# A change to a kernel

A Trainium2 kernel in Tile. Each change is traced through the code before it is run; then its result is given, and at the end why.

## The inputs

From the reference program:

~~~python
D_MODEL = 1024
BATCH = 1
SEQ = 256
DEPTH = 2
N_EVEN = (DEPTH + 1) // 2
N_ODD = DEPTH // 2
POOL_WINDOWS = (2, 4, 8, 16)
POOL_GROUPS = len(POOL_WINDOWS)
POOL_GROUP_DIM = D_MODEL // POOL_GROUPS
SSM_EXPAND = 2
SSM_D_INNER = SSM_EXPAND * D_MODEL
SSM_HEAD_DIM = 64
SSM_N_HEADS = SSM_D_INNER // SSM_HEAD_DIM
SSM_N_GROUPS = 8
SSM_HEADS_PER_GROUP = SSM_N_HEADS // SSM_N_GROUPS
SSM_D_STATE = 128
SSM_CONV = 4
SSM_CHUNK = 128
SSM_BC_DIM = SSM_N_GROUPS * SSM_D_STATE
SSM_CONV_DIM = SSM_D_INNER + 2 * SSM_BC_DIM
SSM_IN_DIM = SSM_D_INNER + SSM_CONV_DIM + SSM_N_HEADS
D_FF_DENSE = 2816
N_EXPERTS = 8
TOP_K = 2
D_FF_EXPERT = 3584
NORM_EPS = 1e-6
SSM_NORM_EPS = 1e-5
DT_MIN = 1e-3
DT_MAX = 1e-1
kernel_name = "hybrid_pool_ssd_moe_trunk"
_drawn_inputs = setup_inputs
def setup_inputs(seed: int = 0) -> dict:
    key = jax.random.key(seed)
    ks = jax.random.split(key, 32)
    f32 = jnp.float32
    def nrm(k, shape, fan_in):
        return jax.random.normal(k, shape, f32) * (fan_in ** -0.5)
    def gain(k, shape):
        return 1.0 + 0.1 * jax.random.normal(k, shape, f32)
    dt0 = jnp.exp(jax.random.uniform(ks[14], (N_ODD, SSM_N_HEADS), f32)
                  * (np.log(DT_MAX) - np.log(DT_MIN)) + np.log(DT_MIN))
    dt_bias = dt0 + jnp.log(-jnp.expm1(-dt0))
    return {
        "x": jax.random.normal(ks[0], (BATCH, SEQ, D_MODEL), f32),
        "pool_norm_w": gain(ks[1], (N_EVEN, D_MODEL)),
        "pool_w": nrm(ks[2], (N_EVEN, POOL_GROUPS, POOL_GROUP_DIM, POOL_GROUP_DIM), POOL_GROUP_DIM),
        "pool_scale": 0.5 + 0.05 * jax.random.normal(ks[3], (N_EVEN, D_MODEL), f32),
        "dense_norm_w": gain(ks[4], (N_EVEN, D_MODEL)),
        "dense_w_gate": nrm(ks[5], (N_EVEN, D_MODEL, D_FF_DENSE), D_MODEL),
        "dense_w_up": nrm(ks[6], (N_EVEN, D_MODEL, D_FF_DENSE), D_MODEL),
        "dense_w_down": nrm(ks[7], (N_EVEN, D_FF_DENSE, D_MODEL), D_FF_DENSE),
        "ssd_norm_w": gain(ks[8], (N_ODD, D_MODEL)),
        "ssd_w_in": nrm(ks[9], (N_ODD, D_MODEL, SSM_IN_DIM), D_MODEL),
        "ssd_conv_w": 0.5 * jax.random.normal(ks[10], (N_ODD, SSM_CONV, SSM_CONV_DIM), f32),
        "ssd_conv_b": 0.02 * jax.random.normal(ks[11], (N_ODD, SSM_CONV_DIM), f32),
        "ssd_dt_bias": dt_bias,
        "ssd_a_log": jnp.log(jax.random.uniform(ks[12], (N_ODD, SSM_N_HEADS), f32, 1.0, 16.0)),
        "ssd_d": gain(ks[13], (N_ODD, SSM_N_HEADS)),
        "ssd_gate_norm_w": gain(ks[15], (N_ODD, SSM_D_INNER)),
        "ssd_w_out": nrm(ks[16], (N_ODD, SSM_D_INNER, D_MODEL), SSM_D_INNER),
        "moe_norm_w": gain(ks[17], (N_ODD, D_MODEL)),
        "moe_w_router": nrm(ks[18], (N_ODD, D_MODEL, N_EXPERTS), D_MODEL),
        "moe_w_gate": nrm(ks[19], (N_ODD, N_EXPERTS, D_MODEL, D_FF_EXPERT), D_MODEL),
        "moe_w_up": nrm(ks[20], (N_ODD, N_EXPERTS, D_MODEL, D_FF_EXPERT), D_MODEL),
        "moe_w_down": nrm(ks[21], (N_ODD, N_EXPERTS, D_FF_EXPERT, D_MODEL), D_FF_EXPERT),
        "final_norm_w": gain(ks[22], (D_MODEL,)),
    }
def setup_inputs(seed=0):
    import zlib
    import numpy as np
    out = dict(_drawn_inputs(seed))
    spreads = {}
    factors = {}
    for name, (base, spread) in spreads.items():
        noise = np.random.default_rng([zlib.crc32(name.encode()), seed]).standard_normal(out[name].shape)
        drawn = base * np.exp(spread * noise) if base else spread * noise
        out[name] = __import__('jax').numpy.asarray(drawn.astype(out[name].dtype))
    for name, factor in factors.items():
        out[name] = (out[name] * factor).astype(out[name].dtype)
    return out
~~~

## The kernel

This version passes the check below. Parts that the changes do not touch are left out, as marked.

~~~python
from contextlib import ExitStack
import concourse.bass as bass
import concourse.tile as tile
from concourse import mybir
from concourse._compat import with_exitstack
F32 = mybir.dt.float32
F32R = mybir.dt.float32r
BF16 = mybir.dt.bfloat16
I32 = mybir.dt.int32
AF = mybir.ActivationFunctionType
ALU = mybir.AluOpType
AX = mybir.AxisListType
P = 128
D = 1024
T = 256
WINDOWS = (2, 4, 8, 16)
NFD = 11
NPAIR = 4
NE = 8
NFB = 7
NEG = -1e30
C_PN, C_GN, C_CB, C_CW, C_DTB, C_AL, C_MN, C_RT = 0, 8, 24, 56, 184, 185, 186, 194
C_ID = 258
C_IOTA, C_INV, C_TRI8 = C_ID + 128, C_ID + 256, C_ID + 260
NCOL = C_ID + 324
B_ID, B_NEG, B_TRI, B_ONE, B_SEL = 0, 128, 256, 384, 512
NBF = 544
NU = 17
NQ = 9
NQA = 15
NU2 = 5
NHT = 2
HALF = P // 2
NWARM = 12
NWARM2 = 3
class Stream:
    def __init__(self, nc, unit, chunks):
        self.nc, self.chunks = nc, chunks
        self.pools, self.of, self.cur, self.total, self.clock = [], {}, [], 0, 0
        self.add_pool(unit, NU)
        self.nd = self.ns = self.nu = 0
        self.raw, self.parts = {}, {}
        self.used = self.live = self.reserve = 0
        self.look, self.hold = 2, 1
    def add_pool(self, pool, n):
        self.pools.append((pool, [0] * n))
        self.total += n
    def get(self, shape, dt=F32):
        self.used += 1
        assert self.used <= self.total, "units"
        pool, times = min((p for p in self.pools if p[1]), key=lambda p: p[1][0])
        times.pop(0)
        t = pool.tile(shape, dt, tag="u", name="u")
        self.of[id(t)] = (t, times)
        return t
    def put(self, *tiles):
        for t in tiles:
            self.clock += 1
            self.of.pop(id(t))[1].append(self.clock)
            self.used -= 1
    def pump(self, to=1 << 30):
        while self.nd < min(len(self.chunks), to):
            if self.total - self.used <= max(0, self.look + self.hold - self.live) + 1 + self.reserve:
                break
            src, scale = self.chunks[self.nd]
            t = self.get([P, src.shape[-1]])
            self.nc.sync.dma_start(t, src)
            self.raw[self.nd] = t
            self.nd += 1
    def ahead(self, to):
        while self.ns < min(to, len(self.chunks)):
            i = self.ns
            src, scale = self.chunks[i]
            n = src.shape[-1]
            if i not in self.raw:
                self.pump(i + 1)
            raw = self.raw.pop(i)
            hi, lo = self.get([P, n], F32R), self.get([P, n], F32R)
            if i == 0:
                for h in range(2):
                    c = slice(h * D, (h + 1) * D)
                    self.nc.scalar.activation(hi[:, c], raw[:, c], AF.Copy)
                    if h == 0:
                        self.nc.vector.tensor_sub(lo[:, c], raw[:, c], hi.bitcast(F32)[:, c])
                self.rest = lambda: (self.nc.vector.tensor_sub(lo[:, D:], raw[:, D:], hi.bitcast(F32)[:, D:]),
                                     self.put(raw))
            elif scale is None:
                self.nc.scalar.activation(hi, raw, AF.Copy)
                self.nc.vector.tensor_sub(lo, raw, hi.bitcast(F32))
            else:
                for p, s in enumerate(range(0, n, D)):
                    c, w = slice(s, s + D), scale[p]
                    self.nc.scalar.activation(hi[:, c], raw[:, c], AF.Copy, scale=w)
                    self.nc.vector.scalar_tensor_tensor(lo[:, c], raw[:, c], w, hi.bitcast(F32)[:, c],
                                                        op0=ALU.mult, op1=ALU.subtract)
# ... lines 96 to 100 left out
            self.pump()
    def next(self, k, look=None):
        self.ahead(self.nu + 1 + (self.look if look is None else look))
        hi, lo = self.parts.pop(self.nu)
        self.cur.append((hi, lo))
        self.nu += 1
        return (hi.rearrange("p (k f) -> p k f", k=k), lo.rearrange("p (k f) -> p k f", k=k))
    def done(self, n=1):
        for _ in range(n):
            self.put(*self.cur.pop(0))
        self.live -= n
        self.pump()
@with_exitstack
def trunk_kernel(ctx, tc, x, cols, bands, cbf, rows, dskip, poolw, dgate, dup, ddown, wdt, wxbc, wz, wout,
                 mgate, mup, mdown, out, stop=None):
    nc = tc.nc
    cst = ctx.enter_context(tc.tile_pool(name="cst", bufs=1))
    unit = ctx.enter_context(tc.tile_pool(name="unit", bufs=NU))
    qp = ctx.enter_context(tc.tile_pool(name="qp", bufs=NQ))
    sm = ctx.enter_context(tc.tile_pool(name="sm", bufs=1))
    psA = ctx.enter_context(tc.tile_pool(name="psA", bufs=4, space=bass.MemoryType.PSUM))
    psB = ctx.enter_context(tc.tile_pool(name="psB", bufs=4, space=bass.MemoryType.PSUM))
    ctx.enter_context(tc.manual_schedule())
    mm, act, dve, pool = nc.tensor.matmul, nc.scalar.activation, nc.vector, nc.gpsimd
    def pa(shape=(P, 512), dt=F32):
        return psA.tile(list(shape), dt, tag="a", name="a")
    one_tag = []
    def pb(shape=(P, 512), dt=F32):
        if one_tag:
            return pa(shape, dt)
        return psB.tile(list(shape), dt, tag="b", name="b")
    def q(shape=(P, 512), dt=F32):
        return qp.tile(list(shape), dt, tag="q", name="q")
    small_n = [0]
    def small(shape, dt=F32, bufs=1):
        small_n[0] += 1
        return sm.tile(list(shape), dt, name=f"s{small_n[0]}")
    xs = cst.tile([P, 2, D], F32, name="xs")
    col = cst.tile([P, NCOL], F32, name="col")
    cb = cst.tile([P, NBF], BF16, name="cb")
    rowp = ctx.enter_context(tc.tile_pool(name="rowp", bufs=1))
    def row(i, eng=None, pool=None):
        t = (pool or rowp).tile([P, D], F32, tag="row", name="row")
        (eng or nc.scalar).dma_start(t, bass.AP(tensor=rows.tensor, offset=rows.offset + i * D,
                                                ap=[[0, P], [1, D]]))
        return t
    core_scope = ctx.enter_context(ExitStack())
    padp = core_scope.enter_context(tc.tile_pool(name="padp", bufs=1))
    qap = core_scope.enter_context(tc.tile_pool(name="qap", bufs=NQA))
    def qa(shape=(P, 512), dt=F32):
        return qap.tile(list(shape), dt, tag="qa", name="qa")
# ... lines 152 to 154 left out
    dsk = cst.tile([P, 32], F32, name="dsk")
    chunks = [(poolw, None)]
    order = []
    for f in range(NFD):
# ... lines 159 to 162 left out
    for j in range(NPAIR):
        bc, xx = [wxbc[8 + j], wxbc[12 + j]], [wxbc[2 * j], wxbc[2 * j + 1]]
        order += [wz[0], wz[1], wdt] + bc + xx if j == 0 else [wz[2 * j]] + bc + [wz[2 * j + 1]] + xx
    chunks += [(a, None) for a in order]
    for o in range(8):
        chunks.append((wout[o], [col[:, C_GN + 2 * o + e:C_GN + 2 * o + e + 1] for e in range(2)]))
    nbs = NE * NFB
    def gu(src, b):
        return [(src[b // NFB, b % NFB, h], None) for h in range(2)]
    chunks += gu(mgate, 0) + gu(mup, 0)
    for b in range(nbs):
        if b + 1 < nbs:
            chunks += gu(mgate, b + 1) + gu(mup, b + 1)
        chunks += gu(mdown, b)
    chunks[-12:] = chunks[-12:-10] + chunks[-8:-4] + chunks[-10:-8] + chunks[-4:]
    end = chunks.pop()[0]
    chunks += [(end[:, :D], None), (end[:, D:], None)]
    st = Stream(nc, unit, chunks)
    U, free = st.get, st.put
    ident = col[:, C_ID:C_ID + P]
    iota1 = col[:, C_IOTA:C_IOTA + P]
    eps6 = cst.tile([P, 1], F32, name="eps6")
    eps5 = cst.tile([P, 1], F32, name="eps5")
    dve.memset(eps6, 1e-6)
    dve.memset(eps5, 1e-5)
    def table(f):
        act(small([P, 1]), eps6, f)
    def mean_square(src, junk, parts, h, on_act=True):
        c = slice(h * 512, (h + 1) * 512)
        if on_act:
            act(junk[:, c], src[:, c], AF.Square, accum_out=parts[:, h:h + 1])
        else:
            dve.scalar_tensor_tensor(junk[:, c], src[:, c], 1.0, src[:, c], op0=ALU.mult, op1=ALU.mult,
                                     accum_out=parts[:, h:h + 1])
    def rstd(parts):
        s1, rs = small([P, 1]), small([P, 1])
        dve.tensor_add(s1, parts[:, 0:1], parts[:, 1:2])
        act(s1, s1, AF.Sqrt, scale=1.0 / D, bias=eps6)
        dve.reciprocal(rs, s1)
        return rs
    def hilo(hi, lo, src):
        act(hi, src, AF.Copy)
        dve.tensor_sub(lo, src, hi.bitcast(F32))
    def norm(t, w, junk, add):
        parts = small([P, 2])
        for h in range(2):
            add(t, h)
            mean_square(xs[:, t], junk, parts, h)
        rs = rstd(parts)
        for h in range(2):
            c = slice(h * 512, (h + 1) * 512)
            dve.scalar_tensor_tensor(junk[:, c], xs[:, t, c], rs, w[:, c], op0=ALU.mult, op1=ALU.mult)
    def norm_T(t, junk, th, tl):
        for kk in range(2):
            ps = pb((P, 4, P))
            for k in range(4):
                nc.tensor.transpose(ps[:, k], junk[:, (4 * kk + k) * P:(4 * kk + k + 1) * P], ident)
            d = (slice(None), slice(4 * kk, 4 * kk + 4), slice(t * P, (t + 1) * P))
            hilo(th[d], tl[d], ps)
    def wst(ps, wh, wl, f, xh, xl, ks):
        n = len(ks)
        c = slice(f * P, (f + 1) * P)
        for i, k in enumerate(ks):
            mm(ps, wh[:, k, c], xh[:, k], start=i == 0, stop=False)
            mm(ps, wh[:, k, c], xl[:, k], start=False, stop=False)
        for i, k in enumerate(ks):
            mm(ps, wl[:, k, c], xh[:, k], start=False, stop=i == n - 1)
    between = []
    def rows_mm(acc, tiles, start, stop, by_half=False):
        n = len(tiles)
        ops = []
        for i, (lh, ll, wh, wl) in enumerate(tiles):
            ops += [(lh, wh, start and i == 0, False), (ll, wh, False, False)]
        for i, (lh, ll, wh, wl) in enumerate(tiles):
            ops.append((lh, wl, False, stop and i == n - 1))
        for hs in ((0,), (1,)) if by_half else ((0, 1),):
            for a, w, first, last in ops:
                for h in hs:
# ... lines 241 to 243 left out
    def finish(src):
        for t in range(2):
            nc.sync.dma_start(out.rearrange("(t p) d -> p t d", p=P)[:, t], src[:, t])
    st.look = 4
# ... lines 248 to 269 left out
    def half(t, h):
        c = slice(h * 512, (h + 1) * 512)
        act(hh[:, t, c], xs[:, t, c], AF.Copy, scale=rs2[t])
        return lambda: dve.scalar_tensor_tensor(hl[:, t, c], xs[:, t, c], rs2[t], hh.bitcast(F32)[:, t, c],
                                                op0=ALU.mult, op1=ALU.subtract)
    def root(t):
        dve.tensor_add(sums[t], parts2[t][:, 0:1], parts2[t][:, 1:2])
        act(sums[t], sums[t], AF.Sqrt, scale=1.0 / D, bias=eps6)
# ... lines 278 to 295 left out
    for t in range(2):
        for g in range(4):
            for c in range(2):
                ch = slice((2 * g + c) * P, (2 * g + c + 1) * P)
                o = pps[g][c][:, t * P:]
                b = band[:, g, 256:384] if t else band[:, g, :256]
                mm(o, hh[:, t, ch], b, start=t == 0, stop=False)
                mm(o, hl[:, t, ch], b, start=False, stop=t == 1)
    pTs = []
    for g in range(4):
        ph, pl = q((P, 2, T), F32R), q((P, 2, T), F32R)
        for c in range(2):
            w = col[:, C_PN + 2 * g + c:C_PN + 2 * g + c + 1]
            act(ph[:, c], pps[g][c], AF.Copy, scale=w)
            dve.scalar_tensor_tensor(pl[:, c], pps[g][c], w, ph.bitcast(F32)[:, c], op0=ALU.mult, op1=ALU.subtract)
        pTs.append((ph, pl))
    st.rest()
    free(bandu, band, hh, hl)
    pwh, pwl = st.next(8, 0)
    th, tl = U([P, 8, T], F32R), U([P, 8, T], F32R)
    acc = [[pa(), pa()] for t in range(2)]
    for i in range(NWARM2):
        mm(acc[0][0], warm[:, :P], warm[:, 512:], start=True, stop=True)
    def pool_y(t):
        for g in range(4):
            o = acc[t][g // 2][:, (g % 2) * 256:(g % 2) * 256 + 256]
            ph, pl = pTs[g]
            for c in range(2):
                l = slice(t * P, (t + 1) * P)
                mm(o, ph[:, c, l], pwh[:, 2 * g + c], start=c == 0, stop=False)
                mm(o, ph[:, c, l], pwl[:, 2 * g + c], start=False, stop=False)
                mm(o, pl[:, c, l], pwh[:, 2 * g + c], start=False, stop=c == 1)
    def add_pool(t, h):
        s = slice(h * 512, (h + 1) * 512)
        y = qa()
        if t:
            dve.tensor_mul(y, acc[t][h], w_scale[:, s])
        else:
            for i in range(2):
                g = slice(i * 256, i * 256 + 256)
                dve.scalar_tensor_tensor(y[:, g], acc[t][h][:, g], col[:, C_INV + 2 * h + i:C_INV + 2 * h + i + 1],
                                         w_scale[:, h * 512 + i * 256:h * 512 + i * 256 + 256],
                                         op0=ALU.mult, op1=ALU.mult)
        dve.tensor_add(xs[:, t, s], xs[:, t, s], y)
    def add_acc(t, h):
        s = slice(h * 512, (h + 1) * 512)
        dve.tensor_add(xs[:, t, s], xs[:, t, s], acc[t][h])
# ... lines 343 to 354 left out
    def first_block(t):
        l = slice(t * P, (t + 1) * P)
        ps = pb((P, 2, 256))
        for i, (wh, wl) in enumerate(first):
            for k in range(8):
                a, b = th[:, k, l], tl[:, k, l]
                mm(ps[:, i], a, wh[:, k], start=k == 0, stop=False)
                mm(ps[:, i], a, wl[:, k], start=False, stop=False)
                mm(ps[:, i], b, wh[:, k], start=False, stop=k == 7)
        return ps
    def first_act(ps):
        sil = q((P, 256))
        act(sil, ps[:, 0], AF.Silu)
        dve.tensor_mul(sil, sil, ps[:, 1])
        return sil
    st.ahead(3)
    norm(1, w_dense, xn[:, 1], add_pool)
    table(AF.Silu)
    first = [st.next(8, 0), st.next(8, 0)]
    f0 = first_block(0)
    norm_T(1, xn[:, 1], th, tl)
# ... lines 376 to 380 left out
    acc = [[pa(), pa()] for t in range(2)]
    def down(f, parts, w=None, ts=(0, 1)):
        dh, dl = w or st.next(2)
        for t in ts:
            l = slice(t * P, (t + 1) * P)
            rows_mm(acc[t], [(parts[0][:, c, l], parts[1][:, c, l], dh[:, c], dl[:, c]) for c in range(2)],
                    f == 0, f == NFD - 1, f == NFD - 1)
        if w is None:
            st.done()
    parts = []
    st.look = 2
    for f in range(NFD):
# ... lines 393 to 397 left out
        if f:
            gps = pb((P, 2, T))
            wh, wl = st.next(8)
            for c in range(2):
                wst(gps[:, c], wh, wl, c, th, tl, range(8))
            st.done()
            sil = q((P, 2, T))
            act(sil, gps, AF.Silu)
            ups = pb((P, 2, T))
            wh, wl = st.next(8)
            for c in range(2):
                wst(ups[:, c], wh, wl, c, th, tl, range(8))
            st.done()
            if f == 1:
# ... lines 412 to 424 left out
    st.reserve = 2
    last = [st.next(2, 2), st.next(2, 1)]
    for i in range(2):
        down(NFD - 2 + i, parts[NFD - 2 + i], last[i], (0,))
# ... lines 429 to 437 left out
    norm_T(0, xn[:, 0], thz, tlz)
    st.ahead(st.nu + 2)
    down(NFD - 1, parts[NFD - 1], last[1], (1,))
    st.done(2)
    norm(1, w_ssd, xn[:, 1], add_acc)
    st.reserve, st.look = 2, 2
    th, tl = thz, tlz
    nega = cst.tile([P, 1], F32, name="nega")
    nc.scalar.dma_start(dsk, bass.AP(tensor=dskip.tensor, offset=dskip.offset, ap=[[0, P], [1, 32]]))
    acs3 = padp.tile([96, T], BF16, name="acs3")
    tmaj = padp.tile([P, 2, P], F32, name="tmaj")
    def dt_part():
        wh, wl = st.next(8)
        dps = pb((P, T))
        wst(dps, wh, wl, 0, th, tl, range(8))
        st.done()
        act(nega, col[:, C_AL:C_AL + 1], AF.Exp)
# ... lines 455 to 461 left out
        kc = small([P, 8])
        for i, k in enumerate(odd):
            pool.memset(kc[:, i:i + 1], 1.0 / k)
        pool.tensor_scalar(r, e, 2.0, None, op0=ALU.add)
# ... lines 466 to 503 left out
        ps = pa((P, 2, P))
        for c in range(2):
            nc.tensor.transpose(ps[:, c], stk[:, c * P:(c + 1) * P], ident)
        act(tmaj, ps, AF.Copy)
        yield
    def hb(what, c, j):
        o = what * 32 + 8 * j
        return tmaj[:, c, o:o + 8, None].to_broadcast([P, 8, 64])
    pads = [padp.tile([P, 2, T + 4], F32, name=f"pad{i}") for i in range(2)]
# ... lines 513 to 515 left out
    def xbc_chunk(ct0):
        wh, wl = st.next(8)
        ps = pb((P, 2, T))
        for c in range(2):
            wst(ps[:, c], wh, wl, c, th, tl, range(8))
        st.done()
        pad = pads[npad[0] % 2]
        npad[0] += 1
        act(pad[:, :, 4:], ps, AF.Copy)
        r = q((P, 2, T))
        w = [[col[:, C_CW + 4 * (ct0 + c) + k:C_CW + 4 * (ct0 + c) + k + 1] for k in range(4)] for c in range(2)]
# ... lines 527 to 533 left out
        return r
    def z_tile(zps, t, i, wh, wl):
        l = slice(t * P, (t + 1) * P)
        for k in range(4):
            mm(zps[t], th[:, 4 * i + k, l], wh[:, k], start=i == 0 and k == 0, stop=False)
            mm(zps[t], tl[:, 4 * i + k, l], wh[:, k], start=False, stop=False)
        for k in range(4):
            mm(zps[t], th[:, 4 * i + k, l], wl[:, k], start=False, stop=i == 1 and k == 3)
    def z_chunk(zps, i):
        wh, wl = st.next(4)
        for t in range(2):
            z_tile(zps, t, i, wh, wl)
        st.done()
    yT = {}
    ssq = cst.tile([P, 2, NPAIR], F32, name="ssq")
    def core(j, B, C, X, sz):
# ... lines 550 to 552 left out
        bt = qa((P, 2, P))
        act(bt, bps, AF.Copy)
        xt = []
        def x_tokens(c):
            ps = pa((P, 2, 2, P))
            for i in range(2):
                for s in range(2):
                    nc.tensor.transpose(ps[:, i, s], X[i][:, s, c * P:(c + 1) * P], ident)
            xt.append(qa((P, 8, 64)))
            act(xt[c].rearrange("p h d -> p (h d)"), ps.rearrange("p i s d -> p (i s d)"), AF.Copy)
        x_tokens(0)
        yield
# ... lines 565 to 579 left out
        W = {}
# ... lines 581 to 599 left out
        S = qa((P, 2, 256))
        act(S, sps, AF.Copy)
        def diag(c):
            yps = pa((P, 8, 64))
            for h in range(8):
                mm(yps[:, h], W[h // 4, c][:, h % 4], xdt[c][:, h], start=True, stop=True)
            return yps
        def gated(c, eng):
            yf = xd[c].rearrange("p h d -> p (h d)")
            eng.tensor_mul(yf, yf, sz[c])
            return lambda: act(sz[c], yf, AF.Square, accum_out=ssq[:, c, j:j + 1])
# ... lines 611 to 626 left out
        if j % 2 == 0:
            yT[j // 2] = (U([P, 8, T], F32R), U([P, 8, T], F32R))
        yh, yl = yT[j // 2]
        for t in range(2):
            ps = pa((P, 4, P))
            for k in range(4):
                nc.tensor.transpose(ps[:, k], xd[t].rearrange("p h d -> p (h d)")[:, k * P:(k + 1) * P], ident)
            d = (slice(None), slice(4 * (j % 2), 4 * (j % 2) + 4), slice(t * P, (t + 1) * P))
            hilo(yh[d], yl[d], ps)
        square()
    cores = {}
    def step(*js):
        for j in js:
            if j in cores:
                next(cores[j], None)
    for j in range(NPAIR):
        zps = [pb(), pb()]
        if j == 0:
            zw = [st.next(4, 1), st.next(4, 0)]
            for i in range(2):
                z_tile(zps, 0, i, *zw[i])
# ... lines 648 to 653 left out
            dtg = dt_part()
            next(dtg)
        else:
            z_chunk(zps, 0)
            if j == 1:
                next(dtg)
            step(j - 2)
        B = xbc_chunk(16 + 2 * j)
        if j == 0:
            next(dtg)
        step(j - 2, j - 1)
        C = xbc_chunk(24 + 2 * j)
        if j == 1:
            next(dtg)
        step(j - 1)
        if j:
# ... lines 670 to 676 left out
        X = []
        for i in range(2):
            X.append(xbc_chunk(4 * j + 2 * i))
            act(X[i], X[i], AF.Silu)
            if j == 0:
                next(dtg)
            step(j - 1)
        cores[j] = core(j, B, C, X, sz)
# ... lines 685 to 688 left out
    def add_out(t, h):
        s = slice(h * 512, (h + 1) * 512)
        dve.scalar_tensor_tensor(xs[:, t, s], acc[t][h], rgr[:, t:t + 1], xs[:, t, s], op0=ALU.mult, op1=ALU.add)
    def route_x(t, h):
        s = slice(h * 512, (h + 1) * 512)
        xw = q()
        pool.tensor_mul(xw, xs[:, t, s], w_moe[:, s])
        act(hnh[:, t, s], xw, AF.Copy)
        return lambda eng: eng.tensor_sub(hnl[:, t, s], xw, hnh.bitcast(F32)[:, t, s])
    def route_T(t):
        xT = [q((P, 4, P)), q((P, 4, P))]
        for kk in range(2):
            ps = pa((P, 4, P))
            for k in range(4):
                nc.tensor.transpose(ps[:, k], xs[:, t, (4 * kk + k) * P:(4 * kk + k + 1) * P], ident)
            (act(xT[kk], ps, AF.Copy) if kk else dve.tensor_copy(xT[kk], ps))
        return xT
    def route_l(t, xT):
        lps = pa((P, 8))
        def part(k):
            return lambda: mm(lps, xT[k // 4][:, k % 4], rtw[:, k], start=k == 0, stop=k == 7)
        return lps, [part(k) for k in range(8)]
    def out_proj(o, w=None, ts=(0, 1), by_half=False):
        wh, wl = w or st.next(2)
        yh, yl = yT[o // 4]
        k = [(2 * o + e) % 8 for e in range(2)]
        for t in ts:
            l = slice(t * P, (t + 1) * P)
            rows_mm(acc[t], [(yh[:, k[e], l], yl[:, k[e], l], wh[:, e], wl[:, e]) for e in range(2)],
                    o == 0, o == 7, by_half)
        if w is None:
            st.done()
    tri8 = col[:, C_TRI8:C_TRI8 + 64].rearrange("p (a e) -> p a e", a=8)
    cgt, ceq = q((P, 2, 8, 8)), q((P, 2, 8, 8))
    rank = small([P, 2, 8])
    sel = selb = small([P, 2, 8], BF16)
    def choose(t):
        other = lg[:, t, None, :].to_broadcast([P, 8, 8])
        own = lg[:, t, :, None].to_broadcast([P, 8, 8])
        dve.tensor_tensor(cgt[:, t], other, own, op=ALU.is_gt)
        dve.tensor_tensor(ceq[:, t], other, own, op=ALU.is_equal)
        dve.tensor_mul(ceq[:, t], ceq[:, t], tri8)
        dve.tensor_add(cgt[:, t], cgt[:, t], ceq[:, t])
        dve.tensor_reduce(rank[:, t], cgt[:, t], axis=AX.X, op=ALU.add)
        dve.tensor_scalar(selb[:, t], rank[:, t], 1.5, None, op0=ALU.is_lt)
    st.reserve, st.look = 2, 2
    acc = [[pb(), pb()] for t in range(2)]
    for o in range(6):
        out_proj(o)
        step(*([NPAIR - 2, NPAIR - 1] if o < 2 else [NPAIR - 1]))
        if o == 3:
            free(*yT[0])
    step(NPAIR - 1)
    core_scope.close()
    unit2 = ctx.enter_context(tc.tile_pool(name="unit2", bufs=NU2))
    htp = ctx.enter_context(tc.tile_pool(name="htp", bufs=NHT))
    st.add_pool(unit2, NU2)
    def U2(shape, dt=F32):
        return unit2.tile(shape, dt, tag="u", name="u")
    table(AF.Sqrt)
    rg, rgr = small([P, 2]), small([P, 2])
    dve.tensor_reduce(rg, ssq, axis=AX.X, op=ALU.add)
    act(rg, rg, AF.Sqrt, scale=1.0 / 2048, bias=eps5)
    dve.reciprocal(rgr, rg)
    last = [st.next(2, 2), st.next(2, 1)]
    hnh, hnl = U([P, 2, D], F32R), U([P, 2, D], F32R)
    for i in range(2):
        out_proj(6 + i, last[i], (0,))
    sq2 = [small([P, 2]) for t in range(2)]
    junk = [q(), q()]
    for h in range(2):
        add_out(0, h)
        act(junk[0], xs[:, 0, h * 512:(h + 1) * 512], AF.Square, accum_out=sq2[0][:, h:h + 1])
    rs2 = [rstd(sq2[0])]
    out_proj(6, last[0], (1,))
    xT = route_T(0)
    lps0, parts = route_l(0, xT)
    between += parts
    out_proj(7, last[1], (1,), True)
    for h in range(2):
        route_x(0, h)(dve)
    dve.tensor_copy(lg[:, 0], lps0)
    for h in range(2):
        add_out(1, h)
        act(junk[1], xs[:, 1, h * 512:(h + 1) * 512], AF.Square, accum_out=sq2[1][:, h:h + 1])
    free(*yT[1])
    st.hold = 2
    st.done(2)
    if stop == "ssd":
        return finish(xs)
    xT = route_T(1)
    lps1, parts = route_l(1, xT)
    for p in parts:
        p()
    for low in [route_x(1, h) for h in range(2)]:
        low(pool)
    wps = pb()
    def keep_warm(n):
        for i in range(n):
            mm(wps, cb[:, B_ID:B_ID + P], cb[:, :512], start=True, stop=True)
# ... lines 789 to 802 left out
    pos1 = cst.tile([P, 2, 8], F32, name="pos1")
    dve.tensor_mul(pos1, pps, sel)
    nh, pos_o, pos_e = small([P, 8]), cst.tile([P, 2, 8], F32, name="pos_o"), cst.tile([P, 2, 8], F32, name="pos_e")
# ... lines 806 to 809 left out
    few = cst.tile([P, 8], F32, name="few")
    dve.tensor_scalar(few, cps, HALF + 0.5, None, op0=ALU.is_lt)
    many = cst.tile([P, 8], I32, name="many")
    dve.tensor_scalar(many, cps, HALF + 0.5, None, op0=ALU.is_gt)
    shift = cst.tile([P, P], F32R, name="shift")
    pool.memset(shift.bitcast(F32)[:, HALF:], 0.0)
    pool.tensor_copy(shift[:, :HALF], ident[:, HALF:])
    comb = cst.tile([P, 2, 8, 2], F32, name="comb")
    flag = cst.tile([P, 1], I32, name="flag")
    def combine():
        top, den, ex = small([P, 2]), small([P, 2]), small([P, 2, 8])
        for t in range(2):
            dve.tensor_scalar(lg[:, t], lg[:, t], rs2[t], None, op0=ALU.mult)
            pool.tensor_copy(comb[:, t, :, 1], rs2[t].to_broadcast([P, 8]))
        dve.tensor_reduce(top, lg, axis=AX.X, op=ALU.max)
        dve.tensor_sub(ex, lg, top[:, :, None].to_broadcast([P, 2, 8]))
        act(ex, ex, AF.Exp)
        dve.tensor_mul(ex, ex, sel)
        dve.tensor_reduce(den, ex, axis=AX.X, op=ALU.add)
        dve.reciprocal(den, den)
        dve.tensor_mul(comb[:, :, :, 0], ex, den[:, :, None].to_broadcast([P, 2, 8]))
        cmx = small([P, 1])
        dve.tensor_reduce(cmx, cps, axis=AX.X, op=ALU.max)
        dve.tensor_scalar(flag, cmx, 128.5, None, op0=ALU.is_gt)
# ... lines 834 to 836 left out
    def gather(e0, pos, alloc=U):
        pr = Pair()
        pr.D = q((P, 2, 2, P), F32R)
        Dp = pr.D.rearrange("p t e (s a) -> p t e s a", a=2)
        for a in range(2):
            dve.tensor_tensor(Dp[:, :, :, :, a], iota1[:, None, None, :HALF].to_broadcast([P, 2, 2, HALF]),
                              pos[a][:, :, e0:e0 + 2, None].to_broadcast([P, 2, 2, HALF]), op=ALU.is_equal)
        pr.x = [alloc([P, 8, 2, P], F32R) for e in range(2)]
        Dv = pr.D.rearrange("p t e s -> p t (e s)")
        if e0 == 0 and pos[2] is pos1:
            keep_warm(3)
        yield pr
        for kk in range(4):
            ph, pl = pa((P, 2, T)), pb((P, 2, T))
            for src, ps in ((hnh, ph), (hnl, pl)):
                for k in range(2):
                    c = slice((2 * kk + k) * P, (2 * kk + k + 1) * P)
                    for t in range(2):
                        mm(ps[:, k], src[:, t, c], Dv[:, t], start=t == 0, stop=t == 1)
            for e in range(2):
                s = slice(e * P, (e + 1) * P)
                act(pr.x[e][:, 2 * kk:2 * kk + 2, 0], ph[:, :, s], AF.Copy)
            for e in range(2):
                s = slice(e * P, (e + 1) * P)
                dve.tensor_copy(pr.x[e][:, 2 * kk:2 * kk + 2, 1], pl[:, :, s])
            if kk == 0:
                plain = q((P, 2, 2, P))
                dve.tensor_tensor(plain, iota1[:, None, None, :].to_broadcast([P, 2, 2, P]),
                                  pos[2][:, :, e0:e0 + 2, None].to_broadcast([P, 2, 2, P]), op=ALU.is_equal)
            yield pr
        ps = pb((P, 2, 2))
        for e in range(2):
            for i, one_hot in enumerate((pr.D.bitcast(F32), plain)):
                for t in range(2):
                    mm(ps[:, e, i:i + 1], one_hot[:, t, e], comb[:, t, e0 + e, i:i + 1], start=t == 0, stop=t == 1)
        pr.g = small([P, 2, 2])
        dve.tensor_copy(pr.g, ps)
        yield pr
    def transposed_slots(pr, e, dt=None):
        ps = pb((P, 2, P))
        for t in range(2):
            nc.tensor.transpose(ps[:, t], pr.D.bitcast(F32)[:, t, e], ident)
        dt = dt or sm.tile([P, 2, P], F32R, tag="dt", name="dt", bufs=2)
        act(dt, ps, AF.Copy)
        return dt
    def scatter_part(dt, yh, yl, t, h):
        ps = pa() if h else pb()
        mm(ps, dt[:, t], yh[h], start=True, stop=False)
        mm(ps, dt[:, t], yl[h], start=False, stop=True)
        s = slice(h * 512, (h + 1) * 512)
        dve.tensor_add(xs[:, t, s], xs[:, t, s], ps)
    def scatter(dt, yh, yl):
        for t in range(2):
            for h in range(2):
                scatter_part(dt, yh, yl, t, h)
    def gate_out(acc, g, y=None):
        y = y or [q(dt=F32R) for _ in range(4)]
        yh, yl = y[:2], y[2:]
        for h in range(2):
            act(yh[h], acc[h], AF.Copy, scale=g)
            dve.scalar_tensor_tensor(yl[h], acc[h], g, yh[h].bitcast(F32), op0=ALU.mult, op1=ALU.subtract)
        return yh, yl
    todo = []
    def either(e, large, small):
        ready = todo[:]
        todo.clear()
        def products(ops):
            for o in ops:
                mm(*o[:3], start=o[3], stop=o[4], skip_group_check=True)
        def fold(m, low, ps):
            mm(ps, m, low, start=False, stop=True, skip_group_check=True)
        with tc.If(many_r[e] > 0) as branch:
            n = len(large) - 4
            products(large[:n])
            for f, m, low, ps, _ in ready:
                if f != e:
                    fold(m, low, ps)
            products(large[n:])
        with branch.Else():
            n = len(small) - 4
            products(small[:n])
            for f, m, low, ps, _ in ready:
                fold(m, low, ps)
            products(small[n:])
        for t in ready:
            t[-1]()
    shifts = {}
    def later(e, ps, then):
        low = q(dt=F32R)
        act(low, ps, AF.Copy)
        todo.append((e, shifts.get(e, shift), low, ps, then))
    def gmm(ps, b):
        e = b // NFB
        x = pair[e // 2].x[e % 2]
        large, small = [], []
        for i, (wh, wl) in enumerate([st.next(4) for i in range(2)]):
            ends = [], []
            for k in range(4):
                kk, first, last = 4 * i + k, i == 0 and k == 0, i == 1 and k == 3
                both = x[:, kk].rearrange("p a s -> p (a s)")[:, ::2]
                large += [(ps, x[:, kk, 0], wh[:, k], first, False), (ps, x[:, kk, 1], wh[:, k], False, False)]
                ends[0].append((ps, x[:, kk, 0], wl[:, k], False, last))
                small.append((ps, both, wh[:, k], first, False))
                ends[1].append((ps, both, wl[:, k], False, last))
            large += ends[0]
            small += ends[1]
        if b == 1:
            either(e, large[:12], small[:8])
            either(e, large[12:], small[8:])
        else:
            either(e, large, small)
        st.done(2)
    pair = {}
    pr = None
    gen = gather(0, (pos_e, pos_o, pos1))
    for _ in range(5):
        pair[0] = next(gen)
    many_r = []
    def load_flag():
        e = len(many_r)
        many_r.append(nc.values_load(many[0:1, e:e + 1], engines=(mybir.EngineType.PE,), min_val=0, max_val=1,
                                     skip_runtime_bounds_check_because="a comparison's result"))
    load_flag()
    st.ahead(st.nu + 2)
    def gate(b):
        ps, sil, e = pa(), q(), b // NFB
        gmm(ps, b)
        def then():
            if b == 0:
                next(gen)
            act(sil, ps, AF.Silu, scale=pair[e // 2].g[:, e % 2, 1:2])
            if b == nbs - 1:
                table(AF.Sqrt)
        later(e, ps, then)
        return sil
    def up(b, sil):
        ps, e = pa(), b // NFB
        gmm(ps, b)
        later(e, ps, lambda: dve.scalar_tensor_tensor(sil, ps, pair[e // 2].g[:, e % 2, 1:2], sil,
                                                      op0=ALU.mult, op1=ALU.mult))
        return sil
    def Tr(h):
        ps = pb((P, 4, P))
        for k in range(4):
            nc.tensor.transpose(ps[:, k], h[:, k * P:(k + 1) * P], ident)
        hx = htp.tile([P, 4, P, 2], F32R, tag="ht", name="ht")
        hilo(hx[:, :, :, 0], hx[:, :, :, 1], ps)
        return hx
    def down_part(b, acc, hx, tiles):
        first, last = b % NFB == 0, b % NFB == NFB - 1
        large, small = [], []
        for ks, (dh, dl) in zip(tiles, [st.next(len(ks)) for ks in tiles]):
            ends = [], []
            for i, k in enumerate(ks):
                both = hx[:, k].rearrange("p s a -> p (s a)")[:, :P]
                for h in range(2):
                    c = slice(h * 512, (h + 1) * 512)
                    s, z = first and k == 0, last and k == 3
                    large.append((acc[h], hx[:, k, :, 0], dh[:, i, c], s, False))
                    small.append((acc[h], both, dh[:, i, c], s, False))
                    ends[0].append((acc[h], hx[:, k, :, 0], dl[:, i, c], False, z))
                    ends[1].append((acc[h], both, dl[:, i, c], False, z))
                for h in range(2):
                    large.append((acc[h], hx[:, k, :, 1], dh[:, i, slice(h * 512, (h + 1) * 512)], False, False))
            large += ends[0]
            small += ends[1]
        if len(tiles) == 1 and len(tiles[0]) == 1:
            large.sort(key=lambda o: o[0] is acc[1])
            small.sort(key=lambda o: o[0] is acc[1])
        either(b // NFB, large, small)
        st.done(len(tiles))
    both = ((0, 1), (2, 3))
    st.reserve = 0
    sil = gate(0)
    combine()
    h = up(0, sil)
    pend = gen = acc = None
    for b in range(nbs - 3):
        e, fb = b // NFB, b % NFB
        if e % 2 == 0 and fb == NFB - 4 and e + 2 < NE:
            st.reserve = 2
        if fb == NFB - 2 and e + 1 < NE:
            shifts[e + 1] = q((P, P), F32R)
            act(shifts[e + 1], shift, AF.Copy, scale=few[:, e + 1:e + 2])
        if fb == 2 and e + 1 < NE:
            load_flag()
        if b == 4:
            more = nc.values_load(flag[0:1, 0:1], min_val=0, max_val=1,
                                  skip_runtime_bounds_check_because="a comparison's result")
        sil = gate(b + 1)
        hx = Tr(h)
        if pend is not None:
            scatter(*pend)
            pend = None
        if e % 2 == 1 and fb == 0 and e + 1 < NE:
            gen = gather(e + 1, (pos_e, pos_o, pos1))
            st.reserve = 0
        if gen is not None:
            pair[e // 2 + 1] = next(gen)
            if fb == NFB - 2:
                gen = None
        h = up(b + 1, sil)
        if (b + 1) % NFB == NFB - 1:
            free(pair[e // 2].x[e % 2])
        if fb == 0:
            acc = [pb(), pb()]
            shifts.clear()
        pr = pair[e // 2]
        if fb == NFB - 1:
            dt = transposed_slots(pr, e % 2)
        down_part(b, acc, hx, both)
        if fb == NFB - 1:
            pend = (dt,) + gate_out(acc, pr.g[:, e % 2, 0:1])
    hT = []
    sil = gate(nbs - 2)
    hT.append(Tr(h))
    h = up(nbs - 2, sil)
    sil = gate(nbs - 1)
    h2 = up(nbs - 1, sil)
    hT.append(Tr(h))
    free(pr.x[1])
    dt = transposed_slots(pr, 1)
    down_part(nbs - 3, acc, hT[0], both)
    down_part(nbs - 2, acc, hT[1], both[:1])
    hT.append(Tr(h2))
    down_part(nbs - 2, acc, hT[1], both[1:])
    down_part(nbs - 1, acc, hT[2], both[:1])
    for k in both[1]:
        down_part(nbs - 1, acc, hT[2], ((k,),))
    assert st.nu == len(chunks)
    y = [U([P, 2, 512], F32R) for h in range(2)]
    scatter(dt, *gate_out(acc, pr.g[:, 1, 0:1], [y[h][:, i] for i in range(2) for h in range(2)]))
    one_tag.append(1)
    with tc.If(more > 0):
        pos2 = [small([P, 2, 8]) for a in range(3)]
        dve.tensor_scalar(pos2[2], pos1, -128.0, None, op0=ALU.add)
        dve.tensor_scalar(pos2[1], pos2[2], 0.5, None, op0=ALU.mult)
        dve.tensor_scalar(pos2[0], pos2[1], 0.5, None, op0=ALU.add)
        for e in range(NE):
            if e % 2 == 0:
                for pr2 in gather(e, pos2, U2):
                    pass
            acc2 = [pa(), pa()]
            for fb in range(NFB):
                pss = []
                for src in (mgate, mup):
                    ps = pa()
                    for i in range(2):
                        w = U2([P, 4, 512])
                        nc.sync.dma_start(w.rearrange("p k f -> p (k f)"), src[e, fb, i])
                        for k in range(4):
                            kk = 4 * i + k
                            mm(ps, pr2.x[e % 2].bitcast(F32)[:, kk, 0], w[:, k], start=kk == 0, stop=False)
                            mm(ps, pr2.x[e % 2].bitcast(F32)[:, kk, 1], w[:, k], start=False, stop=kk == 7)
                    pss.append(ps)
                h, g = q(), pr2.g[:, e % 2, 1:2]
                act(h, pss[0], AF.Silu, scale=g)
                dve.scalar_tensor_tensor(h, pss[1], g, h, op0=ALU.mult, op1=ALU.mult)
                ps = pb((P, 4, P))
                for k in range(4):
                    nc.tensor.transpose(ps[:, k], h[:, k * P:(k + 1) * P], ident)
                hT = q((P, 4, P))
                act(hT, ps, AF.Copy)
                for i in range(2):
                    w = U2([P, 2, D])
                    nc.sync.dma_start(w.rearrange("p k f -> p (k f)"), mdown[e, fb, i])
                    for k in range(2):
                        kk = 2 * i + k
                        for hf in range(2):
                            mm(acc2[hf], hT[:, kk], w[:, k, hf * 512:(hf + 1) * 512],
                               start=fb == 0 and kk == 0, stop=fb == NFB - 1 and kk == 3)
            dt2 = transposed_slots(pr2, e % 2, q((P, 2, P), F32R))
            scatter(dt2, *gate_out(acc2, pr2.g[:, e % 2, 0:1]))
    one_tag.clear()
    table(AF.Sqrt)
    ov = out.rearrange("(t p) d -> p t d", p=P)
    o = U([P, 2, D])
    jk = U([P, 2, D])
    sq = [small([P, 2]) for t in range(2)]
    def final(t, h):
        mean_square(xs[:, t], jk[:, t], sq[t], h)
        if t:
            s = slice(h * 512, (h + 1) * 512)
            pool.tensor_mul(o[:, 1, s], xs[:, 1, s], w_fin[:, s])
    sums, rs = [small([P, 1]) for t in range(2)], [small([P, 1]) for t in range(2)]
    def root(t):
        dve.tensor_add(sums[t], sq[t][:, 0:1], sq[t][:, 1:2])
        act(sums[t], sums[t], AF.Sqrt, scale=1.0 / D, bias=eps6)
    final(0, 0)
    final(0, 1)
    final(1, 0)
    root(0)
    final(1, 1)
    dve.reciprocal(rs[0], sums[0])
    for h in range(2):
        s = slice(h * 512, (h + 1) * 512)
        dve.scalar_tensor_tensor(o[:, 0, s], xs[:, 0, s], rs[0], w_fin[:, s], op0=ALU.mult, op1=ALU.mult)
        nc.sync.dma_start(ov[:, 0, s], o[:, 0, s])
        if h == 0:
            root(1)
            dve.reciprocal(rs[1], sums[1])
    for h in range(2):
        s = slice(h * 512, (h + 1) * 512)
        act(o[:, 1, s], o[:, 1, s], AF.Copy, scale=rs[1])
        nc.sync.dma_start(ov[:, 1, s], o[:, 1, s])
def _columns(v, n):
    return v.reshape(n, P).T
def layout(np, inputs):
    f32 = np.float32
    a = {k: np.asarray(v) for k, v in inputs.items()}
    r = {}
    r["x"] = a["x"].reshape(T, D)
    inv = np.ones((P, 4), f32)
    band = np.zeros((P, 4, 272), f32)
    tt = np.arange(P)[:, None]
    for g, w in enumerate(WINDOWS):
        to = np.arange(T)[None, :]
        cnt = np.minimum(to + 1, w)
        full = (to >= w - 1)
        m = ((tt <= to) & (tt > to - w)).astype(f32) - np.where(tt == to, cnt, 0)
# ... lines 1157 to 1165 left out
    r["cols"] = np.concatenate([
# ... lines 1167 to 1171 left out
        ident, iota1, inv, tri8], axis=1)
    bf = mybir.dt.np(BF16) if hasattr(mybir.dt, "np") else None
    if bf is None:
        import ml_dtypes
# ... lines 1176 to 1185 left out
    def kf(w, n):
        return w.reshape(8, P, n, 256).transpose(2, 1, 0, 3).reshape(n, P, 2048)
    def kd(w, n):
        return w.reshape(n, 2, P, D).transpose(0, 2, 1, 3).reshape(n, P, 2048)
# ... lines 1190 to 1202 left out
_INS = ["x", "cols", "bands", "cbf", "rows", "dskip", "poolw", "dgate", "dup", "ddown", "wdt", "wxbc", "wz", "wout",
        "mgate", "mup", "mdown"]
def kernel(**inputs):
# ... lines 1206 to 1211 left out
    for name in _INS:
        v = np.ascontiguousarray(arrays[name])
        feed[f"in_{name}"] = v
        args.append(nc.dram_tensor(f"in_{name}", v.shape, mybir.dt.from_np(v.dtype), kind="ExternalInput").ap())
    args.append(nc.dram_tensor("out_0", (T, D), F32, kind="ExternalOutput").ap())
    with tile.TileContext(nc) as tc:
        trunk_kernel(tc, *args)
    r = run_bass_kernel_spmd(nc, [feed], core_ids=[0])
    return np.asarray(r.results[0]["out_0"]).reshape(1, T, D)
~~~

## The check

Each version is built for the chip and then run in the instruction-level simulator with its race detector on. The run must end, and the outputs must be finite and agree with the reference within bounds. A version can fail by a data race, a semaphore race, a deadlock, NaN or inf, wrong values, a read of memory that it has not written, or a refusal by the build. The simulator fills memory that was never written with NaN and refuses most reads of bytes that still belong to an earlier tile. Tile gives a tile its slot at its first write; tiles of one tag take their slots in the order in which the code first writes them, while other ready work may be reordered; a deadlock over slots is found when the kernel is built.

## Change 1, to the kernel above

~~~diff
--- before.py
+++ after.py
@@ -744,7 +744,7 @@
     htp = ctx.enter_context(tc.tile_pool(name="htp", bufs=NHT))
     st.add_pool(unit2, NU2)
     def U2(shape, dt=F32):
-        return unit2.tile(shape, dt, tag="u", name="u")
+        return unit.tile(shape, dt, tag="u", name="u")
     table(AF.Sqrt)
     rg, rgr = small([P, 2]), small([P, 2])
     dve.tensor_reduce(rg, ssq, axis=AX.X, op=ALU.add)
@@ -929,7 +929,13 @@
         e = b // NFB
         x = pair[e // 2].x[e % 2]
         large, small = [], []
-        for i, (wh, wl) in enumerate([st.next(4) for i in range(2)]):
+        halves = [st.next(4) for i in range(1 if b == 1 else 2)]
+        for i in range(2):
+            if i == len(halves):
+                either(e, large, small)
+                large, small = [], []
+                halves.append(st.next(4))
+            wh, wl = halves[i]
             ends = [], []
             for k in range(4):
                 kk, first, last = 4 * i + k, i == 0 and k == 0, i == 1 and k == 3
@@ -940,17 +946,15 @@
                 ends[1].append((ps, both, wl[:, k], False, last))
             large += ends[0]
             small += ends[1]
-        if b == 1:
-            either(e, large[:12], small[:8])
-            either(e, large[12:], small[8:])
-        else:
-            either(e, large, small)
+        either(e, large, small)
         st.done(2)
     pair = {}
     pr = None
     gen = gather(0, (pos_e, pos_o, pos1))
-    for _ in range(5):
-        pair[0] = next(gen)
+    pair[0] = next(gen)
+    combine()
+    for _ in range(4):
+        next(gen)
     many_r = []
     def load_flag():
         e = len(many_r)
@@ -962,8 +966,6 @@
         ps, sil, e = pa(), q(), b // NFB
         gmm(ps, b)
         def then():
-            if b == 0:
-                next(gen)
             act(sil, ps, AF.Silu, scale=pair[e // 2].g[:, e % 2, 1:2])
             if b == nbs - 1:
                 table(AF.Sqrt)
@@ -1008,7 +1010,7 @@
     both = ((0, 1), (2, 3))
     st.reserve = 0
     sil = gate(0)
-    combine()
+    next(gen)
     h = up(0, sil)
     pend = gen = acc = None
     for b in range(nbs - 3):
@@ -1061,11 +1063,6 @@
     hT.append(Tr(h2))
     down_part(nbs - 2, acc, hT[1], both[1:])
     down_part(nbs - 1, acc, hT[2], both[:1])
-    for k in both[1]:
-        down_part(nbs - 1, acc, hT[2], ((k,),))
-    assert st.nu == len(chunks)
-    y = [U([P, 2, 512], F32R) for h in range(2)]
-    scatter(dt, *gate_out(acc, pr.g[:, 1, 0:1], [y[h][:, i] for i in range(2) for h in range(2)]))
     one_tag.append(1)
     with tc.If(more > 0):
         pos2 = [small([P, 2, 8]) for a in range(3)]
@@ -1095,25 +1092,31 @@
                 ps = pb((P, 4, P))
                 for k in range(4):
                     nc.tensor.transpose(ps[:, k], h[:, k * P:(k + 1) * P], ident)
-                hT = q((P, 4, P))
-                act(hT, ps, AF.Copy)
+                hT2 = q((P, 4, P))
+                act(hT2, ps, AF.Copy)
                 for i in range(2):
                     w = U2([P, 2, D])
                     nc.sync.dma_start(w.rearrange("p k f -> p (k f)"), mdown[e, fb, i])
                     for k in range(2):
                         kk = 2 * i + k
                         for hf in range(2):
-                            mm(acc2[hf], hT[:, kk], w[:, k, hf * 512:(hf + 1) * 512],
+                            mm(acc2[hf], hT2[:, kk], w[:, k, hf * 512:(hf + 1) * 512],
                                start=fb == 0 and kk == 0, stop=fb == NFB - 1 and kk == 3)
             dt2 = transposed_slots(pr2, e % 2, q((P, 2, P), F32R))
             scatter(dt2, *gate_out(acc2, pr2.g[:, e % 2, 0:1]))
     one_tag.clear()
+    for k in both[1]:
+        down_part(nbs - 1, acc, hT[2], ((k,),))
+    assert st.nu == len(chunks)
     table(AF.Sqrt)
+    y = [U([P, 2, 512], F32R) for h in range(2)]
+    yh, yl = gate_out(acc, pr.g[:, 1, 0:1], [y[h][:, i] for i in range(2) for h in range(2)])
     ov = out.rearrange("(t p) d -> p t d", p=P)
     o = U([P, 2, D])
     jk = U([P, 2, D])
     sq = [small([P, 2]) for t in range(2)]
     def final(t, h):
+        scatter_part(dt, yh, yl, t, h)
         mean_square(xs[:, t], jk[:, t], sq[t], h)
         if t:
             s = slice(h * 512, (h + 1) * 512)
~~~

### Trace

1. Hunks.
- H1: `U2` allocates from `unit` (tag "u", `NU` = 17) instead of `unit2` (`NU2` = 5). `U2` is used only inside `tc.If(more > 0)`.
- H2/H3: `gmm` for b == 1 fetches its second weight pair after the first `either`.
- H3: `combine()` moves to just after the first `next(gen)`; four more `next(gen)` follow.
- H4/H5: the sixth `next(gen)`, which writes `pr.g`, moves from `then` of `gate(0)` to the line after `gate(0)`.
- H6: the last two `down_part` calls, `y`, `gate_out` and `scatter` leave their place before the If.
- H7: `hT` becomes `hT2` inside the If. The two `down_part` calls and `gate_out` follow the If. `scatter_part` moves into `final`.

2. `gmm` split. Each half gives 8 + 4 = 12 large and 4 + 4 = 8 small products, equal to the old `[:12]` and `[:8]`. `start` is at i=0, k=0 and `stop` at i=1, k=3. `st.done(2)` pops both pairs. The products are unchanged, and only the prefetch in `ahead` comes later.

3. `combine()` earlier. It reads `lg`, `rs2[t]`, `sel` and `cps`. `cps` is already read by `few` and `many`, and `sel` by `pos1`, all above. Before `combine()` runs, `rs2[1]` and `lg[:, 1]` have no printed writer; the lines are left out (789 to 802, 806 to 809, 834 to 836), but they precede `gather(0, ...)` and no later printed line outside `combine()` writes them. `cps` is now released earlier, which eases its PSUM tag. `combine` allocates only `small` tiles.

4. `pr.g` before its first read? The generator yields 1 + 4 + 1 = 6 times: one, then four, then `next(gen)` after `gate(0)`. The sixth reads `comb`, written by `combine()`. `then` of gate(0) runs at `t[-1]()` in the `either` of `up(0)`, after the sixth step wrote `g`. The read follows the write.

5. `q` ring at the start (9 slots). First writes in order: D, plain, low(gate 0), sil0, low(up 0). `plain` is read at the sixth step, before sil0 is written, so lifetimes shrink. The `pb` for `g` is evacuated at once by `dve.tensor_copy(pr.g, ps)`.

6. Rename. After the If the code now reads `hT[2]`. With `hT2` inside, the list survives. `dt`, `acc` and `pr` are not rebound inside (`dt2`, `acc2`, `pr2`, and `transposed_slots` gets a `q` tile there). `todo` is empty: up(55)'s entry was consumed in `down_part(nbs - 3, ...)`.

7. PSUM across the If. `acc` holds two `psB` slots with open groups. `one_tag.append(1)` sends every `pb` inside to `pa`, so no matmul inside touches those banks. The Trainium skill, "PSUM — Partial Sum Buffer", states that a first matmul clears written-bits only in its own bank. The k = 2, 3 products after the If therefore still add. No tag "a" tile is live at entry. Inside, `acc2` plus `pss` fill 4 slots, and the transpose's `ps` waits for the Silu read of `pss[0]`, unchanged.

8. Which "u" slots does the stream hold at the If? The last two chunks are `end[:, :D]` and `end[:, D:]`, consumed by the two moved `down_part` calls. Call them L−2 and L−1. `down_part(nbs - 1, ..., both[:1])` calls `st.next` with nu = L−3 and look = 2, so `ahead(L)` splits both before the If, if not earlier. Four tiles (two hi, two lo) are written before the If and read only after it. Their raws are put (lines 96 to 100 left out). `hnh` and `hnl`: no printed `free` for them. `pr.x[1]` is freed, and `pair[3].x[0]` is freed at b + 1 = 48. So up to 6 stream tiles stay live, spread over `unit` and `unit2` by `get`.

9. What does the If need of "u"? `gather(e, pos2, U2)` allocates 2 tiles `pr2.x`, which live for two experts, plus streamed `w` tiles, each read by eight or four matmuls and then free. The minimum is about 3 and more only overlaps. `unit` has 17 slots, at most 6 held, leaving at least 11. On `unit2`, 5 slots less up to 4 held could have blocked, and H1 removes that. Sizes: `[P, 8, 2, P]`, `[P, 4, 512]` and `[P, 2, D]` are each 8192 bytes per partition, the same as stream chunks of 2048 fp32, so the tag does not grow.

10. Do slots rotate in strict order? If they did, the If's many allocations would reach a slot held by one of the four live tiles and wait for a read after the If. `Stream.get` picks by free time, with `put` in arbitrary order, and long-lived tiles such as `th`, `yT` and `hnh` share the tag with hundreds of short chunks. That works only if any free slot is taken. The passing If also read `hnh` while cycling `unit2`. A held slot is therefore skipped, not waited on.

11. Tiles live across the If. `hT[2]` (tag "ht", 2 slots) and `dt` (tag "dt", 2 slots) are not allocated inside, so neither tag is contended. New in kind: tiles of `unit` written before the block and read after it, while the block allocates from the same tag. The Trainium skill does not say how the builder treats this. Step 9 shows free slots suffice.

12. After the If. `down_part` with one tile of one k: large has 6 products, small has 4, so `n` is 2 and 0, as before. `z` is set at k = 3. These conditional blocks follow the outer block instead of preceding it, using `many_r[7]`, loaded at b = 44 on PE and held across it. `st.next(1)` views `[P, D]` as `[P, 1, D]`. `st.nu == len(chunks)` holds after both. `y`, `o` and `jk` are 4 `U` tiles, against at most 2 still counted of 22.

13. `final` with `scatter_part`. All four (t, h) are called once: (0,0), (0,1), (1,0), (1,1). Each adds into `xs[:, t, s]` on VectorE with one PSUM input, before `mean_square` reads that half. `pool.tensor_mul` reads `xs[:, 1, s]` in SBUF after the add for the same h. `root(0)` follows both t = 0 halves. The `o[:, 0, s]` writes come after both adds. `yh = [y[0][:,0], y[1][:,0]]` and `yl = [y[0][:,1], y[1][:,1]]`, unchanged. With `one_tag` cleared, h = 0 takes a `pb` slot. `acc` holds 2 of 4 and is released by `gate_out`, so there is room.

14. Values. The overflow block adds into `xs` before expert 7's scatter rather than after. The sum is the same up to rounding. `gather` inside reads `hnh`, `hnl` and `comb`, not `xs`. `table(AF.Sqrt)` adds one small activation on `eps6`, written at the start.

15. Forecast. No printed line yields a race, an unwritten read or a wrong sum. The riskiest new access is the If's allocation from `unit` while four split weight tiles stay live across it. It is closed by `NU = 17` against at most 6 held, and by free-slot allocation. The open accumulation in `acc` is closed by `one_tag.append(1)`. A build-time slot deadlock at the block boundary is the remaining possibility, but a pass is expected.

Verdict before the run: it passes the check (chance of passing: 69 in 100).

### Result

The version deadlocked.

~~~text
DeadlockException: Deadlock detected!
Tile u_14970 (needed by I-14960, BassTileConditionalBlock from kernel.py::1067) is waiting for a slot of tag 'u' (without tag= or offset=, a tile's tag is its name) of pool 'unit' (bufs=17); only 5 of that tag's slots are held (by u_14910, u_14935, u_14936, u_4251, u_4252), but this control-flow block can't start until as many are free as its body uses.
If the tiles on a line above must be live at the same time, raise bufs= for their tag or give some of them another tag.
  line 1220, in kernel: with tile.TileContext(nc) as tc:
~~~

## Trying a fix

The outer `tc.If(more > 0)` waits for as many free slots of `unit` as its body uses. Its body makes 8 × 7 × 6 weight tiles and eight `pr2.x` tiles, so likely all 17. Five are held. `u_4251` and `u_4252` are likely `hnh` and `hnl`, which the body itself reads; `u_14910`, `u_14935` and `u_14936` fit three of the last two chunks' four halves, whose readers moved behind the block. `U2` drawing from `unit` set it off; step 9 counted a minimum, not the reservation. Returning `U2` to `unit2` is not enough: the fourth half is then likely there, and all 5 slots are needed. So `Stream.get` must stop using `unit2` before `next` at L-4, whose `ahead(L - 1)` splits chunk L-2.

~~~diff
--- before.py
+++ after.py
@@ -745,5 +745,5 @@
     st.add_pool(unit2, NU2)
     def U2(shape, dt=F32):
-        return unit.tile(shape, dt, tag="u", name="u")
+        return unit2.tile(shape, dt, tag="u", name="u")
     table(AF.Sqrt)
     rg, rgr = small([P, 2]), small([P, 2])
@@ -1062,4 +1062,6 @@
     down_part(nbs - 2, acc, hT[1], both[:1])
     hT.append(Tr(h2))
+    st.pools.pop()
+    st.total -= NU2
     down_part(nbs - 2, acc, hT[1], both[1:])
     down_part(nbs - 1, acc, hT[2], both[:1])
~~~

All four halves now lie in `unit`, which the block no longer allocates from; every `unit2` tile has its last use before the block. About 8 units are counted at the cut and at most 12 afterwards, below 17, and `y`, `o` and `jk` also fit. Tag "a" is empty at the block and no "q" tile seems to cross it. Left-out lines of `ahead` and a hidden second fault beyond the block are the remaining risk. Chance of passing: 84 in 100.

The patched version passed the check.

The run confirms that with `U2` back on `unit2` and that pool closed to the stream beforehand, the build gets past the block and the check passes; nothing was run on a chip. Neither half was run alone. "every `unit2` tile has its last use before the block" overlooks the body's own `U2` tiles. The patch cures the fault and keeps the moved reads. It gives up H1's larger pool and five stream units.

## Why change 1 failed

As the message puts it, this conditional block can't start until as many slots of the tag are free as its body uses, whatever the smallest number that it could live on.

Before the change one thing protected these lines. The stream had consumed its last chunk before the block, so no weight tile stayed live in `unit2`.

On a chip. The build stops while the instructions are being ordered, so no program exists and nothing reaches a chip.

The trace in hindsight. Step 9 went wrong: "The minimum is about 3 and more only overlaps". It took the least number of live tiles for the block's demand, and never counted the 344 allocations that the unrolled body makes on a 17-slot tag.

Step 10 carried straight-line behaviour into the block: "The passing If also read `hnh` while cycling `unit2`. A held slot is therefore skipped". That shows skipping only if `hnh` lies in `unit2`, which was not checked, and the message likely places it in `unit`.

Step 11 saw the new case and closed it with "Step 9 shows free slots suffice". `assert st.nu == len(chunks)` ahead of the block showed that the passing code had taken every stream chunk before it entered. Step 15 repeated the false closure, "closed by `NU = 17` against at most 6 held", though it rightly kept a slot deadlock at the block boundary as the remaining possibility.

Step 9 also said of a block on `unit2` that "H1 removes that", which is false: H1 moved the wait to `unit`, where five slots are held. Step 8's bound of 6 over both pools agrees with the 5 reported in `unit`. Tiles may stay live across the block, as the patched version shows with the four halves in `unit`, so long as every tag that the body draws from still has as many free slots as the body's allocations cycle through.

To carry over. When a `tc.If` body is pointed at another pool, or reads are moved from before the block to after it, list the tiles of that tag that still hold a slot when the block starts, and compare the free slots with what the body's allocations cycle through, not with the least it could live on.
